# A change to a kernel

A Trainium2 kernel in raw Bass. Each change is traced through the code before it is run; then its result is given, and at the end why.

## The inputs

From the reference program:

~~~python
D_MODEL = 1024
BATCH = 1
SEQ = 512
DEPTH = 2
CONF_WIDTH = 512
CONF_KERNEL = 31
SC_WIDTH = 512
SC_KERNEL = 3
MLA_HEADS = 8
QK_NOPE = 64
QK_ROPE = 32
V_HEAD = 64
Q_LORA = 384
KV_LORA = 256
MLA_WIDTH = MLA_HEADS * V_HEAD
ROPE_THETA = 10000.0
Q_BLOCK = 128
N_BRANCH = 3
LN_EPS = 1e-5
RMS_EPS = 1e-6
DEEPNORM_ALPHA = (2 * DEPTH) ** 0.25
DEEPNORM_BETA = (8 * DEPTH) ** -0.25
ADA_SCALE = 0.5
IN_SIZES = (2 * CONF_WIDTH, CONF_WIDTH, 3 * SC_WIDTH, SC_WIDTH, Q_LORA, KV_LORA, QK_ROPE, MLA_WIDTH, N_BRANCH * D_MODEL)
D_IN = 2 * CONF_WIDTH + CONF_WIDTH + 3 * SC_WIDTH + SC_WIDTH + Q_LORA + KV_LORA + QK_ROPE + MLA_WIDTH + N_BRANCH * D_MODEL
CTX_LEN = 256
GRID_W = 64
N_MIXERS = 2
EXPAND = 2
D_INNER = EXPAND * D_MODEL
MLSTM_HEADS = 4
MLSTM_HEAD_DIM = D_INNER // MLSTM_HEADS
CHUNK = 64
CONV_K = 3
FOURIER_GROUPS = 8
FOURIER_GROUP_DIM = D_INNER // FOURIER_GROUPS
N_MLSTM_LAYERS = (DEPTH + 1) // 2
N_FOURIER_LAYERS = DEPTH // 2
EPS = 1e-6
H = MLSTM_HEADS
def setup_inputs(seed=0):
    out = dict(first_inputs(seed))
    for name, value in second_inputs(seed + 1).items():
        if name != "x":
            out[name + "_2"] = value
    return out
def setup_inputs(seed=0):
    import zlib
    import numpy as np
    out = dict(_drawn_inputs(seed))
    spreads = {}
    factors = {'b_ada': 8.0,
     'conv_a_w': 2.808,
     'conv_a_b': 8.0,
     'ln_a_g': 8.0,
     'ln_a_b': 8.0,
     'q_norm_g': 8.0,
     'kv_norm_g': 8.0,
     'w_uq': 8.0,
     'w_ukv': 4.372,
     'w_c_out': 4.558,
     'm_conv_b_2': 3.446,
     'm_b_i_2': 8.0}
    for name, (base, spread) in spreads.items():
        noise = np.random.default_rng([zlib.crc32(name.encode()), seed]).standard_normal(out[name].shape)
        drawn = base * np.exp(spread * noise) if base else spread * noise
        out[name] = __import__('jax').numpy.asarray(drawn.astype(out[name].dtype))
    for name, factor in factors.items():
        out[name] = (out[name] * factor).astype(out[name].dtype)
    return out
~~~

## The kernel

This version passes the check below. Parts that the changes do not touch are left out, as marked.

~~~python
from contextlib import ExitStack
import numpy as np
import concourse.bass as bass
from concourse import mybir
F32 = mybir.dt.float32
F32R = mybir.dt.float32r
I32 = mybir.dt.int32
ACT = mybir.ActivationFunctionType
ALU = mybir.AluOpType
AX = mybir.AxisListType.X
D = 1024
KT = D // 128
S = 512
# ... lines 14 to 17 left out
HEADS, NOPE, ROPE, VH = 8, 64, 32, 64
# ... lines 19 to 22 left out
SM_SCALE = (NOPE + ROPE) ** -0.5
# ... lines 24 to 41 left out
PER_LAYER = 87
# ... lines 43 to 65 left out
NVEC = _at
class Count:
    def __init__(self, known):
        self.n, self.at, self.known = 0, {}, known
# ... lines 70 to 77 left out
        self.at[label] = self.n
    def when(self, *label):
        return self.known[label] if self.known is not None else 1
def program(nc, io, known):
    ctx = ExitStack()
    with ctx:
        base = (nc.sbuf_base + 63) // 64 * 64
        names = [0]
        def at(offset, shape, dtype=F32):
            names[0] += 1
            return nc.alloc_sbuf_tensor_at(f"t{names[0]}_{offset}", list(shape), dtype, offset=base + offset)
# ... lines 89 to 93 left out
        R_T, R_Q, R_V, R_C = 138 * KB, 148 * KB, 180 * KB, 196 * KB
        T = 2 * KB
        x = at(R_H, [128, KT, S])
        uH, uL = at(R_U, [128, KT, S], F32R), at(R_U + 16 * KB, [128, KT, S], F32R)
        w_raw = [at(R_W + 4 * KB * i, [128, BLK]) for i in range(RING)]
        w_hi = [at(R_W + 4 * KB * (RING + i), [128, BLK], F32R) for i in range(RING)]
        w_lo = [at(R_W + 4 * KB * (2 * RING + i), [128, BLK], F32R) for i in range(RING)]
        ada_raw = [at(R_ADA + T * i, [128, S]) for i in range(2)]
        ada_row = at(136 * KB, [128, S])
        ada_first = [at(o * KB, [128, 2, S]) for o in (*range(92, 133, 4), *range(148, 164, 4), 144, *range(164, 196, 4))]
        q_lat, kv_lat = at(R_L, [128, 3, S]), at(R_L + 3 * T, [128, 2, S])
        qnH, qnL = at(R_L + 5 * T, [128, 3, S], F32R), at(R_L + 8 * T, [128, 3, S], F32R)
        knH, knL = at(R_L + 11 * T, [128, 2, S], F32R), at(R_L + 13 * T, [128, 2, S], F32R)
        PA = TAPS_A - 1
        a_pad, a_acc = at(R_L, [128, NA, PA + S]), at(R_L + 5 * T, [128, NA, S])
        aH, aL = at(R_L + 9 * T, [128, NA, S], F32R), at(R_L, [128, NA, S], F32R)
        sig = [at(R_H + (4 + i) * T, [128, S]) for i in range(4)] + [at(R_L + (13 + i) * T, [128, S]) for i in range(2)]
        bH, bL = at(R_B, [128, NA, S], F32R), at(R_B + 8 * KB, [128, NA, S], F32R)
        x_old = at(R_B, [128, KT, S])
        tmp = [at(R_T + T * i, [128, S]) for i in range(5)]
        b_pad = at(R_L + 9 * T, [128, TAPS_B - 1 + S])
        o_rows = at(R_L + 13 * T, [128, HEADS * VH])
        qf, kf = at(R_Q, [96, HEADS, S]), at(R_Q + 16 * KB, [96, HEADS, S])
        mH, mL = at(R_Q, [128, KT, S], F32R), at(R_Q + 16 * KB, [128, KT, S], F32R)
        v_tok = at(R_V, [128, 4, HEADS * VH])
        prob, prob_t = at(R_V + 8 * KB, [128, 2, S]), at(R_V + 12 * KB, [128, 2, S])
        cH, cL = at(R_V, [128, NA, S], F32R), at(R_V + 8 * KB, [128, NA, S], F32R)
        a_gate, o_t = at(R_H, [128, NA, S]), at(R_H + 8 * KB, [128, NA, S])
        rope = at(R_C, [128, S])
        ident, mask, ones = (at(R_C + T + 512 * i, [128, 128]) for i in range(3))
        vec = at(R_C + 2 * T, [128, NVEC])
        o_small = R_C + 2 * T + 4 * NVEC
        o_small += -o_small % 64
        c_in = at(o_small, [128, KT, 4])
        c_act = at(o_small + 128, [128, KT, 4])
        c_t = at(o_small + 256, [128, KT, 4])
        ada = at(o_small + 384, [128, 5, 3 * KT])
# ... lines 131 to 137 stand in the diff
        assert base + o_small <= nc.sbuf_usable_end, o_small
        banks = [ctx.enter_context(nc.psum_tensor(f"bank{i}", [128, 512], F32)) for i in range(8)]
        x_park = nc.dram_tensor("x_park", [KT, 128, S], F32, kind="Internal").ap()
        pe_done, act_done, dve_done = sem("pe_done"), sem("act_done"), sem("dve_done")
        weights_hi, weights_lo = sem("weights_hi"), sem("weights_lo")
        raw_landed = [sem(f"raw_landed{i}") for i in range(RING)]
        ada_landed = [sem(f"ada_landed{i}") for i in range(2)]
        ada_first_landed = [sem(f"ada_first_landed{i}") for i in range(ADA_PARTS)]
        ada_sums, ada_taken, gate_taken = sem("ada_sums"), sem("ada_taken"), sem("gate_taken")
        c_landed, consts_landed, pos_landed, x_landed = (sem(f"{n}_landed") for n in ("c", "consts", "pos", "x"))
        x_parked, x_back, out_stored = sem("x_parked"), sem("x_back"), sem("out_stored")
        cH2, cL2 = at(84 * KB, [128, KT, CTX], F32R), at(92 * KB, [128, KT, CTX], F32R)
        xcH, xcL = at(100 * KB, [128, NC, SEQ], F32R), at(112 * KB, [128, NC, SEQ], F32R)
        ctx_x = at(100 * KB, [128, KT, CTX])
        ctx_tmp = [at((108 + i) * KB, [128, CTX]) for i in range(5)]
        kH, kL = at(124 * KB, [128, NC, SEQ], F32R), at(136 * KB, [128, NC, SEQ], F32R)
        qH, qL = at(148 * KB, [128, NC, S], F32R), at(156 * KB, [128, NC, S], F32R)
        qcH, qcL = at(164 * KB, [128, CTX], F32R), at(165 * KB, [128, CTX], F32R)
        xm_f = [at((166 + 3 * i) * KB, [128, SEQ]) for i in range(2)]
        xmH, xmL = at(172 * KB, [128, SEQ], F32R), at(175 * KB, [128, SEQ], F32R)
        grid_pad = at(178 * KB, [128, GR + 2, GW + 2])
        line_pad = at(178 * KB + 2688, [128, CTX + 2])
        c_acc = [at((182 + 3 * i) * KB, [128, SEQ]) for i in range(2)]
        gate_w = at(188 * KB, [128, 3 * NC, 128], F32R)
        c_sig = at(194 * KB, [128, SEQ])
        g_in, g_z, g_e, g_lf, g_one = (at((84 + 3 * i) * KB, [128, SEQ]) for i in range(5))
        g_F = [at((99 + 3 * i) * KB, [128, SEQ]) for i in range(2)]
        g_M = [at((105 + 3 * i) * KB, [128, SEQ]) for i in range(2)]
        g_m = [at((111 + 3 * i) * KB, [128, SEQ]) for i in range(2)]
        g_Mb = at(117 * KB, [128, SEQ])
        xm_t = at(84 * KB, [128, NC, SEQ])
        y_a = at(84 * KB, [128, NC, S])
        vH, vL = at(96 * KB, [128, 6, DH], F32R), at(108 * KB, [128, 6, DH], F32R)
# ... lines 171 to 201 left out
        s_parked, xc_low = sem("s_parked"), sem("xc_low")
        xm_back, xc_back, s_back = sem("xm_back"), sem("xc_back"), sem("s_back")
        A_ORDER = [("x", 0, 0), ("gates", 0), ("x", 0, 1), ("x", 0, 2), ("x", 0, 3)]
        for h in range(MH):
            A_ORDER += [("x", h + 1, 0)] if h + 1 < MH else []
            A_ORDER += [("q", h, 0), ("q", h, 1), ("k", h, 0), ("k", h, 1)]
            A_ORDER += [("gates", h + 1)] + [("x", h + 1, c) for c in (1, 2, 3)] if h + 1 < MH else []
        AB = {key: BASE_A + i for i, key in enumerate(A_ORDER)}
        def B_Z(h): return BASE_B + PER_HEAD_B * h
        def B_W(h): return BASE_B + PER_HEAD_B * h + 8
        def B_FU(g): return BASE_F + (4 * g - 2 if g else 0)
        def B_FZ(g): return BASE_F + 4 * g + (4 if g + 1 < FG else 2)
        B_FO = BASE_F + 4 * FG
        F_BANK = (2, 3, 7)
        S_BANK = ((4, 5), (0, 2))
        V_BANK = (6, 7, 2, 3, 6, 7)
        W_BANK = (0, 1, 6, 7)
        GQ, GK, GV = 0, NC, 2 * NC
        cp, ca, cd = (Count(known and known[i]) for i in range(3))
        p, a, d = cp.mark, ca.mark, cd.mark
        P, A, Dn = cp.when, ca.when, cd.when
        def V(name, l=0, j=0, n=1):
            return vec[:, VEC[name, l] + j:VEC[name, l] + j + n]
        block = ctx.enter_context(nc.Block())
        def B_QL(l): return PER_LAYER * l
        def B_KVL(l): return PER_LAYER * l + 3
        def B_KR(l): return PER_LAYER * l + 5
        def B_UQ(l): return PER_LAYER * l + 6
        def B_UKV(l): return PER_LAYER * l + 9
        def B_A(l): return PER_LAYER * l + 11
        def B_B(l): return PER_LAYER * l + 19
        def B_AG(l): return PER_LAYER * l + 35
        def B_CG(l): return PER_LAYER * l + 39
# ... lines 235 to 241 stand in the diff
            return g * 16 + n if l == 0 else 96 + g * 8 + n // 2
        @block.sync
        def _(sp):
            sp.dma_start(c_in[:], io["c_cols"]).then_inc(c_landed, 16)
            sp.dma_start(vec[:], io["vectors"]).then_inc(consts_landed, 16)
            sp.dma_start(ident[:], io["ident"]).then_inc(consts_landed, 16)
            sp.dma_start(mask[:], io["causal"]).then_inc(consts_landed, 16)
            for k in range(1, 16, 2):
                sp.dma_start(ada_first[k][:], io["w_ada"][2 * k:2 * k + 2].rearrange("t p c -> p t c"))\
                    .then_inc(ada_first_landed[k // 4], 16)
            for r in range(RING):
                sp.dma_start(w_raw[r][:], io["blocks"][r]).then_inc(raw_landed[r], 16)
            for k in range(2):
                sp.dma_start(ada_raw[k][:], io["w_ada"][48 + k]).then_inc(ada_landed[k], 16)
            def load_block(b, slot):
                sp.wait_ge(weights_lo, b + 1)
                sp.dma_start(w_raw[slot][:], io["blocks"][b + RING]).then_inc(raw_landed[slot], 16)
            def load_two_groups(i, l, ahead=2):
                for j in range(24):
                    load_block(i * 24 + (PER_LAYER * l + j), j % RING)
                    for n in range(16):
                        k = ada_block(l, j // 12, n)
                        if ADA_STEPS[n] == j % 12 and (l == 0 or n % 2) and (ahead or k < 96 + 14):
                            sp.wait_ge(ada_sums, i * 32 + (96 * l + 16 * (j // 12) + n + 1))
                            sp.dma_start(ada_raw[k % 2][:], io["w_ada"][i * (32 if l == 0 else 16) + (48 + k + 2)])\
                                .then_inc(ada_landed[k % 2], 16)
            for l in range(L1):
                groups = ADA_PARTS // 2 - (l == L1 - 1)
                with sp.Fori(0, groups) as i:
                    load_two_groups(i, l)
                if l == L1 - 1:
                    load_two_groups(groups, l, ahead=0)
# ... lines 274 to 298 left out
        def _(act):
# ... lines 300 to 310 left out
            for k in range(0, 16, 2):
                first_ada(k)
                if k == 0:
                    act.dma_start(tmp[0][:].bitcast(I32), io["positions"].partition_broadcast(128)).then_inc(pos_landed, 16)
                    act.wait_ge(c_landed, 16)
                    act.activation(c_t[:], c_in[:], ACT.Tanh, scale=0.5).then_inc(act_done, a("c_tanh"))
# ... lines 317 to 330 left out
            def layer_out(l, j):
                act.wait_ge(dve_done, Dn(l, "x_norm", j))
                act.activation(x[:, j, :], x[:, j, :], ACT.Identity, bias=V("ln_b", l, j), scale=V("ln_g", l, j))\
# ... lines 334 to 346 left out
            def norm_std(cols, n, label, tmp=tmp, bank=3):
                act.wait_ge(pe_done, P(*label, "sq", n - 1))
                act.activation(tmp[2][:, 0:cols], banks[bank][:, 0:cols], ACT.Sqrt, bias=eps_rms[:], scale=1.0 / (128 * n))\
# ... lines 350 to 353 left out
            for l in range(L1):
# ... lines 355 to 366 left out
                def evac(dst, bank, label, step, func=ACT.Copy, **kw):
                    act.wait_ge(pe_done, P(*label))
                    act.activation(dst, bank, func, **kw).then_inc(act_done, a(*label))
                    if step is not None:
                        split_to(step + 1 + RING)
                def square(dst, src, label, j, free):
                    if free is not None:
                        act.wait_ge(pe_done, P(*free))
                    act.wait_ge(act_done, A(l, label, j))
                    act.activation(dst, src, ACT.Square).then_inc(act_done, a(l, label + "_sq", j))
                for j in range(3):
                    evac(q_lat[:, j, :], banks[(0, 1, 4)[j]][:], (l, "q_lat", j), B_QL(l) + j)
                for j in range(3):
                    square(tmp[j % 2][:], q_lat[:, j, :], "q_lat", j, (l, "q_sq", j - 2) if j >= 2 else None)
                evac(kv_lat[:, 0, :], banks[1][:], (l, "kv_lat", 0), B_KVL(l))
                act.wait_ge(pe_done, P(l, "q_sq", 2))
                act.activation(tmp[2][:], banks[2][:], ACT.Sqrt, bias=eps_rms[:], scale=1.0 / QL).then_inc(act_done, a(l, "q_std"))
                evac(kv_lat[:, 1, :], banks[0][:], (l, "kv_lat", 1), B_KVL(l) + 1)
                for j in range(2):
                    square(tmp[j % 2][:], kv_lat[:, j, :], "kv_lat", j, None)
                for j in range(3):
                    act.wait_ge(dve_done, Dn(l, "qn", j))
                    act.activation(qnH[:, j, :], q_lat[:, j, :], ACT.Copy).then_inc(act_done, a(l, "qnH", j))
                act.wait_ge(pe_done, P(l, "k_rope"))
                split_to(B_KR(l) + 1 + RING)
                act.wait_ge(pe_done, P(l, "kv_sq", 1))
                act.activation(tmp[0][:], banks[2][:], ACT.Sqrt, bias=eps_rms[:], scale=1.0 / KVL).then_inc(act_done, a(l, "kv_std"))
                for h in range(HEADS):
                    evac(qf[0:NOPE, h, :], banks[Q_BANK[h % 4]][0:NOPE, :], (l, "q", h), None)
                    if h == 2:
                        for j in range(2):
                            act.wait_ge(dve_done, Dn(l, "kn", j))
                            act.activation(knH[:, j, :], kv_lat[:, j, :], ACT.Copy).then_inc(act_done, a(l, "knH", j))
                    if h in (2, 5, 7):
                        split_to(B_UQ(l) + RING + (h + 1) * 3 // 8)
                for h in range(HEADS):
                    evac(kf[0:NOPE, h, :], banks[KV_BANK[h % 2]][0:NOPE, :], (l, "k", h), None)
# ... lines 404 to 419 stand in the diff
                    n = (i + 1) * 128
                    act.wait_ge(pe_done, P(l, "probs_t", u))
                    if u >= 2:
                        act.wait_ge(pe_done, P(l, "pv", u - 2))
                    act.activation(prob_t[:, u % 2, 0:n], banks[5][:, 0:n], ACT.Copy).then_inc(act_done, a(l, "probs_t", u))
                    unit[0] += 1
                def o_turn(i):
                    act.wait_ge(pe_done, P(l, "o_t", i))
                    if l:
                        act.wait_ge(x_parked, 16 * KT)
                    act.activation(o_t[:, :, i * 128:(i + 1) * 128], banks[5][:].rearrange("p (c q) -> p c q", c=NA),
# ... lines 431 to 439 stand in the diff
                            if unit[0] > 1 and unit[0] % HEADS == 1:
                                o_turn(unit[0] // HEADS - 1)
                            probs_unit()
                for j in range(NA):
                    def mid(j=j):
                        act.wait_ge(pe_done, P(l, "a2", j))
                        if j >= 2:
                            act.wait_ge(dve_done, Dn(l, "a", j - 2))
                        act.activation(tmp[j % 2][:], banks[0][:], ACT.Tanh, scale=0.5).then_inc(act_done, a(l, "a2", j))
                        split_to(B_A(l) + 2 * j + 1 + RING)
                    units(2 * j, mid)
                    def mid(j=j):
                        act.wait_ge(pe_done, P(l, "a1", j))
                        split_to(B_A(l) + 2 * j + 2 + RING)
                    units(2 * j + 1, mid)
                for j in range(NA):
                    for k, name in enumerate(("xb", "gc", "gb", "bg")):
                        def mid(j=j, k=k, name=name):
                            act.wait_ge(pe_done, P(l, name, j))
                            if name == "xb":
                                if j:
                                    act.wait_ge(dve_done, Dn(l, "bc", j - 1))
                                act.activation(tmp[2][:], banks[k % 2][:], ACT.Copy).then_inc(act_done, a(l, "xb", j))
                            if name == "bg":
                                if j == 0:
                                    act.wait_ge(dve_done, Dn(l, "a", NA - 1))
                                else:
                                    act.wait_ge(dve_done, Dn(l, "bsilu", j - 1))
                                act.activation(tmp[0][:], banks[k % 2][:], ACT.Tanh, scale=0.5).then_inc(act_done, a(l, "bg", j))
                            split_to(B_B(l) + 4 * j + k + 1 + RING)
                        units(8 + 4 * j + k, mid)
                    act.wait_ge(dve_done, Dn(l, "b", j))
                    act.activation(bH[:, j, :], tmp[1][:], ACT.Copy).then_inc(act_done, a(l, "bH", j))
                for j in range(NA):
                    def mid(j=j):
# ... lines 475 to 479 left out
                        act.activation(tmp[0][:], banks[j % 2][:], ACT.Tanh, scale=0.5).then_inc(act_done, a(l, "ag", j))
                        split_to(B_AG(l) + j + 1 + RING)
                    units(24 + j, mid)
                for j in range(NA):
# ... lines 484 to 488 left out
                    act.activation(tmp[0][:], banks[j % 2][:], ACT.Tanh, scale=0.5).then_inc(act_done, a(l, "cg", j))
# ... lines 490 to 495 left out
                    act.activation(cH[:, j, :], tmp[1][:], ACT.Copy, scale=0.5).then_inc(act_done, a(l, "cH", j))
                def merge_gate(j, k):
# ... lines 498 to 503 left out
                    act.activation(sig[3 * c + k][:], banks[(3 * c + k) % 2][:], ACT.Tanh, scale=0.5)\
# ... lines 505 to 515 left out
                act.activation(tmp[2][:], banks[3][:], ACT.Sqrt, bias=eps_ln[:], scale=1.0 / WA).then_inc(act_done, a(l, "a_std"))
                merge_gate(0, 1)
                for j in range(NA):
# ... lines 519 to 521 left out
                    act.activation(a_acc[:, j, :], a_acc[:, j, :], ACT.Identity, bias=V("ln_a_b", l, j), scale=V("ln_a_g", l, j))\
                        .then_inc(act_done, a(l, "a_affine", j))
                    act.wait_ge(act_done, A(l, "a_affine", j))
                    act.activation(tmp[j % 2][:], a_acc[:, j, :], ACT.Tanh, scale=0.5).then_inc(act_done, a(l, "a_tanh", j))
                merge_gate(0, 2)
                for j in range(NA):
                    act.wait_ge(dve_done, Dn(l, "a_out", j))
                    act.activation(aH[:, j, :], a_acc[:, j, :], ACT.Copy, scale=0.25).then_inc(act_done, a(l, "aH", j))
                    if j:
                        merge_gate(1, j - 1)
                for q in range(4):
# ... lines 533 to 536 left out
                    for c in range(2):
# ... lines 538 to 542 left out
                        act.activation(mH[:, j, :], sig[3 * c][:], ACT.Copy, scale=0.5).then_inc(act_done, a(l, "mH", j))
                for j in range(KT):
# ... lines 545 to 549 left out
                    act.activation(tmp[j % 2][:], banks[j % 2][:], ACT.Copy, scale=ada[:, l, 2 * KT + j:2 * KT + j + 1])\
# ... lines 551 to 579 left out
                act.activation(tmp[2][:], banks[3][:], ACT.Sqrt, bias=eps_ln[:], scale=1.0 / D).then_inc(act_done, a(l, "x_std"))
# ... lines 581 to 608 left out
            def pads(h, c):
                n, b = NC * h + c, xm_f[c % 2]
                act.wait_ge(dve_done, Dn("conv", *divmod(n - 1, NC)) if n else Dn("frames"))
# ... lines 612 to 614 left out
            def xc_tanh(h, c):
                act.wait_ge(dve_done, Dn("conv", h, c))
# ... lines 617 to 635 left out
            for h in range(MH):
# ... lines 637 to 652 left out
                for e in range(NC):
                    act.wait_ge(pe_done, P("k", h, e))
                    act.activation(kH[:, e, CTX:], banks[e % 2][:], ACT.Copy, scale=DH ** -0.5).then_inc(act_done, a("kH", h, e))
                    act.activation(kH[:, e, 0:CTX], banks[2 + e % 2][:, 0:CTX], ACT.Copy, scale=DH ** -0.5).then_inc(act_done, a("kcH", h, e))
# ... lines 657 to 685 left out
            act.activation(m_cols[:, :, 2:4, :], m_cols[:, :, 2:4, :], ACT.Exp, scale=-1.0).then_inc(act_done, a("guard"))
# ... lines 687 to 700 left out
            for h in range(MH):
# ... lines 702 to 727 left out
                def o_tanh(i):
                    act.wait_ge(pe_done, P("o", h, i))
                    act.wait_ge(dve_done, Dn("ya", *divmod(NC * h + i - 1, NC)) if h or i else Dn("m_cols"))
                    act.activation(t2[0][:], banks[0][:], ACT.Tanh, scale=0.5).then_inc(act_done, a("o", h, i))
                    split_to(B_Z(h) + 2 * i + 1 + RING)
                def z_tanh(i):
                    act.wait_ge(pe_done, P("z", h, i))
                    act.activation(t2[1][:], banks[1][:], ACT.Tanh, scale=0.5).then_inc(act_done, a("z", h, i))
# ... lines 736 to 742 left out
                def y_high(c):
# ... lines 744 to 746 left out
                    act.activation(yH[:, c, :], t2[2 + c % 2][:], ACT.Copy, scale=0.25).then_inc(act_done, a("yH", h, c))
# ... lines 748 to 803 left out
            def fz_evac(g):
# ... lines 805 to 807 left out
                act.activation(f_b[:], banks[5][:, 0:HP], ACT.Copy, scale=V("not_first")).then_inc(act_done, a("f_b", g))
                for c in range(2):
# ... lines 810 to 812 left out
                    act.activation(f_s[c][:], banks[c][:], ACT.Tanh, scale=0.5).then_inc(act_done, a("fz", g, c))
                    split_to(B_FZ(g) + c + 1 + RING)
            def fy_high(g):
                for c in range(2):
                    act.wait_ge(dve_done, Dn("fy", g, c))
                    act.activation(fyH[:, 2 * g + c, :], f_s[c][:], ACT.Copy, scale=0.5).then_inc(act_done, a("fyH", g, c))
# ... lines 819 to 837 left out
        def _(dve):
# ... lines 839 to 848 left out
            def low_of(scale, dst, src, hi, *label):
                dve.scalar_tensor_tensor(dst, src, scale, hi.bitcast(F32), ALU.mult, ALU.subtract).then_inc(dve_done, d(*label))
# ... lines 851 to 874 left out
            def products(block):
                l, at = divmod(block, PER_LAYER)
                while made[0] < 16 * ADA_PARTS * (l + 1):
                    g, n = divmod(made[0] - 16 * ADA_PARTS * l, 16)
                    if 12 * g + ADA_STEPS[n] > at:
                        break
                    k = ada_block(l, g, n)
                    which, tile = (n // 8, n % 8) if l == 0 else (n % 2, n // 2)
                    _, col, _ = ADA_PAIR[l][which]
                    acc, src, c = ada_acc[g % 2][which], ada_raw[k % 2], c_act[:, tile, col:col + 1]
                    dve.wait_ge(ada_landed[k % 2], 16 * (k // 2 + 1))
                    if tile == 0:
                        dve.wait_ge(ada_taken, 2 + max(6 * l + g - 1, 0))
                        dve.tensor_scalar(acc[:], src[:], c, None, ALU.mult).then_inc(ada_sums, 1)
                    else:
                        dve.wait_ge(ada_sums, made[0] - (l and 1))
                        dve.scalar_tensor_tensor(acc[:], src[:], c, acc[:], ALU.mult, ALU.add).then_inc(ada_sums, 1)
                    made[0] += 1
# ... lines 893 to 936 left out
            def norm_recip(cols, label, tmp=tmp):
                wa(*label, "std")
                dve.reciprocal(tmp[2][:, 0:cols], tmp[2][:, 0:cols]).then_inc(dve_done, d())
# ... lines 940 to 955 left out
            for l in range(L1):
# ... lines 957 to 975 left out
                products(B_QL(l) + 1)
                if l == 0:
                    wd()
                    first_ada_part(4)
                    products(B_QL(l) + 2)
                    first_ada_part(5)
                products(B_QL(l) + 3)
                wa(l, "q_std")
                dve.reciprocal(tmp[2][:], tmp[2][:]).then_inc(dve_done, d(l, "q_rstd"))
# ... lines 985 to 991 left out
                    cd.also("first_gate")
                for j in range(3):
                    wa(l, "qnH", j)
                    low(qnL[:, j, :], q_lat[:, j, :], qnH[:, j, :], l, "qnL", j)
                products(B_KR(l))
                def rotate(dst, bank, *label):
                    wd()
                    dve.tensor_tensor(tmp[3][64:96, :], bank[64:96, :], rope[64:96, :], ALU.mult).then_inc(dve_done, d())
                    dve.tensor_tensor(tmp[4][64:96, :], bank[96:128, :], rope[96:128, :], ALU.mult).then_inc(dve_done, d())
                    wd()
                    dve.tensor_tensor(dst, tmp[3][64:96, :], tmp[4][64:96, :], ALU.add).then_inc(dve_done, d(*label))
                wp(l, "k_rope")
                rotate(tmp[2][64:96, :], banks[1], l, "k_rope")
                for h in range(HEADS):
                    wp(l, "q", h)
                    rotate(qf[64:96, h, :], banks[Q_BANK[h % 4]], l, "q_pe", h)
                    if h == 1:
                        wa(l, "kv_std")
                        dve.reciprocal(tmp[0][:], tmp[0][:]).then_inc(dve_done, d())
                        wd()
                        for j in range(2):
                            dve.scalar_tensor_tensor(kv_lat[:, j, :], kv_lat[:, j, :], V("kv_norm_g", l, j), tmp[0][:],
                                                     ALU.mult, ALU.mult).then_inc(dve_done, d(l, "kn", j))
                    if h == 3:
                        for j in range(2):
                            wa(l, "knH", j)
                            low(knL[:, j, :], kv_lat[:, j, :], knH[:, j, :], l, "knL", j)
                    if h % 2 and h > 1:
                        products(B_UQ(l) + h // 2 - 1)
                for h in range(HEADS):
                    dve.tensor_copy(kf[64:96, h, :], tmp[2][64:96, :]).then_inc(dve_done, d(l, "k_pe", h))
                wp(l, "v", 3)
# ... lines 1024 to 1033 stand in the diff
                    dve.tensor_tensor(s[:, i * 128:(i + 1) * 128], s[:, i * 128:(i + 1) * 128], mask[:], ALU.add).then_inc(dve_done, d())
                    wd()
                    dve.tensor_reduce(mx[:, u % 2:u % 2 + 1], s[:, 0:(i + 1) * 128], AX, ALU.max).then_inc(dve_done, d())
                    wd()
                    dve.tensor_scalar(nb[:, u % 2:u % 2 + 1], mx[:, u % 2:u % 2 + 1], -SM_SCALE, None, ALU.mult)\
                        .then_inc(dve_done, d(l, "nmax", u))
                def o_unit(u):
# ... lines 1041 to 1047 stand in the diff
                    dve.tensor_scalar(o_rows[:, h * VH:(h + 1) * VH],
                                      banks[6 if u % 2 else 2][:, 0:VH], ri[:, u % 2:u % 2 + 1], None, ALU.mult)\
                        .then_inc(dve_done, d(l, "o", u))
                def conv_a(n):
                    while n and conv[0] < conv_ready[0] * TAPS_A:
                        j, k = conv[0] // TAPS_A, conv[0] % TAPS_A
                        src = a_pad[:, j, k:k + S]
                        if k == 0:
                            wd()
                            dve.tensor_scalar(a_acc[:, j, :], src, V("conv_a_w", l, j * TAPS_A), V("conv_a_b", l, j),
                                              ALU.mult, ALU.add).then_inc(dve_done, d(l, "tap", j, 0))
                        else:
                            wd(l, "tap", j, k - 1)
                            dve.scalar_tensor_tensor(a_acc[:, j, :], src, V("conv_a_w", l, j * TAPS_A + k), a_acc[:, j, :],
                                                     ALU.mult, ALU.add).then_inc(dve_done, d(l, "tap", j, k))
                        conv[0] += 1
# ... lines 1064 to 1072 stand in the diff
                            middle()
                        if n and unit[0]:
                            o_unit(unit[0] - 1)
                        if n:
                            unit[0] += 1
                for j in range(NA):
                    units(2 * j, lambda: None)
                    def mid(j=j):
                        wa(l, "a2", j)
                        wp(l, "a1", j)
                        twice_sigmoid_times(a_pad[:, j, PA:PA + S], tmp[j % 2][:], banks[1][:], l, "a", j)
                        conv_ready[0] += 1
                    units(2 * j + 1, mid)
                for j in range(NA):
                    units(8 + 4 * j, lambda: None)
                    def mid(j=j):
                        wa(l, "xb", j)
                        wp(l, "gc", j)
                        wd()
                        if j == 0:
                            dve.memset(b_pad[:, 0:TAPS_B - 1], 0.0).then_inc(dve_done, d())
                        dve.tensor_tensor(b_pad[:, TAPS_B - 1:], tmp[2][:], banks[1][:], ALU.mult).then_inc(dve_done, d(l, "bp", j))
                        wd()
                        if j == 0:
                            wp(l, "v", 3)
                        else:
                            wa(l, "bH", j - 1)
                        w = lambda k: V("conv_b_w", l, TAPS_B * j + k)
                        dve.tensor_scalar(tmp[2][:], b_pad[:, 0:S], w(0), None, ALU.mult).then_inc(dve_done, d())
                        for k in (1, 2):
                            wd()
                            dve.scalar_tensor_tensor(tmp[2][:], b_pad[:, k:k + S], w(k), tmp[2][:], ALU.mult, ALU.add).then_inc(dve_done, d())
                    units(9 + 4 * j, mid)
# ... lines 1106 to 1129 left out
                products(B_CG(l) + 1)
                conv_a(NA * TAPS_A)
                assert conv[0] == NA * TAPS_A
                for j in range(NA):
                    products(B_CG(l) + j + 1)
# ... lines 1135 to 1148 left out
                dve.reciprocal(tmp[2][:], tmp[2][:]).then_inc(dve_done, d())
# ... lines 1150 to 1152 left out
                products(B_Y(l) + 1)
# ... lines 1154 to 1158 left out
                for j in range(NA):
                    products(B_Y(l) + 2 + j)
                    wa(l, "aH", j)
                    low_of(0.25, aL[:, j, :], a_acc[:, j, :], aH[:, j, :], l, "aL", j)
                for j in range(KT):
                    c = 3 * (j % 2)
                    products(B_Y(l) + 9 * (j // 2) + (9 if j % 2 else 4))
# ... lines 1166 to 1205 left out
                dve.reciprocal(tmp[2][:], tmp[2][:]).then_inc(dve_done, d())
# ... lines 1207 to 1220 left out
            def conv(h, c, first=0, last=12):
# ... lines 1222 to 1241 left out
                if last == len(order):
                    cd.also("conv", h, c)
# ... lines 1244 to 1261 left out
            for c in range(NC):
                conv(0, c)
# ... lines 1264 to 1266 left out
            for h in range(MH):
# ... lines 1268 to 1270 left out
                for e in range(NC):
# ... lines 1272 to 1275 left out
                    if h + 1 < MH:
                        conv(h + 1, 0, 3 * e, 3 * e + 3)
# ... lines 1278 to 1284 left out
                if h + 1 < MH:
                    spread_gates(h + 1)
                    xm_parts(h + 1, 1)
                    for c in (1, 2, 3):
                        conv(h + 1, c)
# ... lines 1290 to 1337 left out
            def weigh(h, i):
# ... lines 1339 to 1354 left out
                dve.reciprocal(den[:, 0:2], den[:, 0:2]).then_inc(dve_done, d())
# ... lines 1356 to 1366 left out
            for h in range(MH):
# ... lines 1368 to 1430 left out
                dve.reciprocal(h_sd[:], h_sd[:]).then_inc(dve_done, d())
# ... lines 1432 to 1494 left out
            dve.reciprocal(f_rstd[:], f_rstd[:]).then_inc(dve_done, d())
# ... lines 1496 to 1500 left out
        def _(pe):
# ... lines 1502 to 1577 left out
            for l in range(L1):
# ... lines 1579 to 1589 left out
                if l == 0:
                    gate_columns(5)
                pe.wait_ge(act_done, A(l, "kv_lat", 0))
                u_chunk(banks[1], B_KR(l), (l, "k_rope"))
                pe.wait_ge(act_done, A(l, "q_std"))
                for j in range(2):
                    pe.wait_ge(act_done, A(l, "kv_lat_sq", j))
                    sum_rows(banks[2], tmp[j % 2][:], 2, j, (l, "kv_sq", j))
                pe.wait_ge(dve_done, Dn(l, "qnL", 2))
                for h in range(HEADS):
                    if h >= 4:
                        pe.wait_ge(act_done, A(l, "q", h - 4))
                        pe.wait_ge(dve_done, Dn(l, "q_pe", h - 4))
                    elif h < 2:
                        pe.wait_ge(dve_done, Dn(l, "k_rope"))
                        pe.wait_ge(act_done, A(l, "kv_lat", 1))
                    tiles = [(B_UQ(l) + (3 * h + k) // 8, (3 * h + k) % 8, qnH[:, k, :], qnL[:, k, :]) for k in range(3)]
                    ends = [B_UQ(l) + i for i in range(3) if 3 * h <= 8 * i + 7 < 3 * h + 3]
                    chunk(banks[Q_BANK[h % 4]][:], tiles, (l, "q", h), ends)
                pe.wait_ge(dve_done, Dn(l, "knL", 1))
                b = B_UKV(l)
                for h in range(HEADS):
                    if h == 0:
                        pe.wait_ge(dve_done, Dn(l, "k_rope"))
                    if h >= 2:
                        pe.wait_ge(act_done, A(l, "k", h - 2))
                    chunk(banks[KV_BANK[h % 2]][:], [(b + k, h, knH[:, k, :], knL[:, k, :]) for k in range(2)], (l, "k", h))
                for t in range(4):
                    pe.wait_ge(act_done, A(l, "v", t - 2) if t >= 2 else A(l, "k", 6 + t))
                    for k in range(2):
                        vh, vl = (w[(b + k) % RING][:].rearrange("p (h c) -> p h c", h=HEADS)[:, :, NOPE:] for w in (w_hi, w_lo))
                        xh, xl = knH[:, k, t * 128:(t + 1) * 128], knL[:, k, t * 128:(t + 1) * 128]
                        mm = product(banks[KV_BANK[t % 2]][:], xh, xl, vh, vl, k == 0, k == 1)
# ... lines 1623 to 1631 stand in the diff
                        pe.wait_ge(dve_done, Dn(l, "k_pe", HEADS - 1))
                    if u >= 2:
                        pe.wait_ge(act_done, A(l, "exp", u - 2))
                    pe.matmul(banks[3 + u % 2][:, 0:(i + 1) * 128], qf[:, h, i * 128:(i + 1) * 128],
                              kf[:, h, 0:(i + 1) * 128], start=True, stop=True).then_inc(pe_done, p(l, "s", u))
                def pv_unit(u):
                    i, h = UNITS[u]
                    pe.wait_ge(act_done, A(l, "probs_t", u))
                    if u >= 2:
                        pe.wait_ge(dve_done, Dn(l, "o", u - 2))
                    for t in range(i + 1):
                        mm = pe.matmul(banks[6 if u % 2 else 2][:, 0:VH], prob_t[:, u % 2, t * 128:(t + 1) * 128],
                                       v_tok[:, t, h * VH:(h + 1) * VH], start=(t == 0), stop=(t == i))
                    mm.then_inc(pe_done, p(l, "pv", u))
                def turn_unit(u):
                    i, h = UNITS[u]
                    if u:
                        pe.wait_ge(act_done, A(l, "probs_t", u - 1))
                    pe.wait_ge(act_done, A(l, "exp", u))
                    for t in range(i + 1):
                        mm = pe.transpose(banks[5][:, t * 128:(t + 1) * 128], prob[:, u % 2, t * 128:(t + 1) * 128], ident[:])
                    mm.then_inc(pe_done, p(l, "probs_t", u))
                def turn_outputs(i):
                    pe.wait_ge(dve_done, Dn(l, "o", 8 * i + 7))
                    pe.wait_ge(act_done, A(l, "probs_t", min(8 * i + 8, 31)))
                    for c in range(NA):
                        mm = pe.transpose(banks[5][:, c * 128:(c + 1) * 128], o_rows[:, c * 128:(c + 1) * 128], ident[:])
# ... lines 1659 to 1667 stand in the diff
                            u = unit[0]
                            tile_done = u > 1 and u % HEADS == 1
                            if tile_done:
                                turn_outputs(u // HEADS - 1)
                            if u:
                                pv_unit(u - 1)
                            if tile_done:
                                pe.wait_ge(act_done, A(l, "o_t", u // HEADS - 1))
                            turn_unit(u)
                            unit[0] += 1
                for j in range(NA):
                    def mid(j=j):
# ... lines 1680 to 1686 stand in the diff
                        if j:
                            pe.wait_ge(dve_done, Dn(l, "a", j - 1))
                        u_chunk(banks[1], B_A(l) + 2 * j + 1, (l, "a1", j))
                    units(2 * j + 1, mid)
                for j in range(NA):
                    for k, name in enumerate(("xb", "gc", "gb", "bg")):
                        def mid(j=j, k=k, name=name):
                            if name == "xb":
                                if j:
                                    pe.wait_ge(dve_done, Dn(l, "bc", j - 1))
                                else:
                                    pe.wait_ge(act_done, A(l, "a2", NA - 1))
                            if name == "gc":
                                pe.wait_ge(dve_done, Dn(l, "bsilu", j - 1) if j else Dn(l, "a", NA - 1))
                            if name == "gb":
                                pe.wait_ge(act_done, A(l, "xb", j))
                            if name == "bg":
                                pe.wait_ge(dve_done, Dn(l, "bp", j))
                            u_chunk(banks[k % 2], B_B(l) + 4 * j + k, (l, name, j))
                        units(8 + 4 * j + k, mid)
                for j in range(NA):
                    def mid(j=j):
                        if j >= 2:
                            pe.wait_ge(dve_done, Dn(l, "ag", j - 2))
                        else:
                            pe.wait_ge(dve_done, Dn(l, ("bc", "bsilu")[j], NA - 1))
                        u_chunk(banks[j % 2], B_AG(l) + j, (l, "ag", j))
                    units(24 + j, mid)
                pv_unit(31)
                for j in range(NA):
                    pe.wait_ge(dve_done, Dn(l, "csilu_", j - 2) if j >= 2 else Dn(l, "ag", 2 + j))
                    u_chunk(banks[j % 2], B_CG(l) + j, (l, "cg", j))
                    if j == 0:
# ... lines 1720 to 1733 left out
                for j in range(NA):
                    pe.wait_ge(act_done, A(l, "a_sq", j))
                    if j == 0:
                        pe.wait_ge(act_done, A(l, "exp", 30))
# ... lines 1738 to 2202 left out
~~~

## The check

Each version is built for the chip and then run in the instruction-level simulator with its race detector on. The run must end, and the outputs must be finite and agree with the reference within bounds. A version can fail by a data race, a semaphore race, a deadlock, NaN or inf, wrong values, a read of memory that it has not written, or a refusal by the build. The simulator fills memory that was never written with NaN and refuses most reads of bytes that still belong to an earlier tile. The race detector takes semaphore waits and drains, with what follows from them, as order. Queue order serves between TensorE's matmuls and transposes, except in the row-tile case below; on another engine it does not order a compute instruction's write after an earlier compute instruction's read, whatever the distance. It also counts as data races, when nothing orders them, two engines on one PSUM bank and 32-partition quadrant, reads included; two matmuls from different row tiles of one tiling mode into one bank and quadrant; and two Pool instructions in which different Q7 cores both read or both write the same 16 partitions, the cores being counted from each operand's start partition. A wait on an engine's compute instruction covers its earlier compute instructions. Most reads of SBUF or PSUM bytes last written under another tensor's name are refused, padding included.

## Change 1, to the kernel above

~~~diff
--- before.py
+++ after.py
@@ -131,7 +131,8 @@
         o_small += 384 + 480 + 32
         eps_ln, eps_rms = at(o_small, [128, 1]), at(o_small + 32, [128, 1])
         scale1 = at(o_small + 64, [128, 2, KT])
-        mx, nb, rs, ri = (at(o_small + 128 + 32 * i, [128, 2]) for i in range(4))
+        mx, nb, ri = (at(o_small + 128 + 32 * i, [128, 2]) for i in range(3))
+        rs = at(o_small + 224, [128, 4])
         o_small += 256
         ada_acc = [[at(o + T * k, [128, S]) for k in range(2)] for o in (R_ADA + 2 * T, o_small)]
         o_small += 2 * T
@@ -235,7 +236,7 @@
         def B_Y(l): return PER_LAYER * l + 43
         def B_O(l): return PER_LAYER * l + 79
         UNITS = [(i, h) for i in range(4) for h in range(HEADS)]
-        def units_of(step): return 1 if step < 24 else 2 if step < 28 else 0
+        def units_of(step): return 0 if step == 0 else 1 if step < 23 else 2 if step < 28 else 0
         ADA_PAIR = [[(1, 0, 1), (3, 1, 4)], [(2, 1, 2), (2, 2, 3)]]
         ADA_STEPS = sorted([*range(12), *range(0, 12, 3)])
         def ada_block(l, g, n):
@@ -404,16 +405,19 @@
                 for t in range(4):
                     evac(v_tok[:, t, :], banks[KV_BANK[t % 2]][:], (l, "v", t), None)
                 split_to(B_UKV(l) + 2 + RING)
-                unit = [0]
+                unit, scored = [0], [0]
                 def exp_unit():
-                    u = unit[0]
+                    u = scored[0]
+                    if u == len(UNITS):
+                        return
+                    scored[0] += 1
                     i, h = UNITS[u]
                     n = (i + 1) * 128
                     act.wait_ge(dve_done, Dn(l, "nmax", u))
                     if u >= 2:
                         act.wait_ge(pe_done, P(l, "probs_t", u - 2))
                     act.activation(prob[:, u % 2, 0:n], banks[3 + u % 2][:, 0:n], ACT.Exp, bias=nb[:, u % 2:u % 2 + 1],
-                                   scale=SM_SCALE, accum_out=rs[:, u % 2:u % 2 + 1]).then_inc(act_done, a(l, "exp", u))
+                                   scale=SM_SCALE, accum_out=rs[:, u % 4:u % 4 + 1]).then_inc(act_done, a(l, "exp", u))
                 def probs_unit():
                     u = unit[0]
                     i, h = UNITS[u]
@@ -431,9 +435,12 @@
                                    ACT.Copy).then_inc(act_done, a(l, "o_t", i))
                 def units(step, middle):
                     n = units_of(step)
+                    if step == 0:
+                        middle()
+                        exp_unit()
+                        return
                     for k in range(max(n, 1)):
-                        if n:
-                            exp_unit()
+                        exp_unit()
                         if k == 0:
                             middle()
                         if n:
@@ -1024,10 +1031,13 @@
                 wd()
                 dve.memset(a_pad[:, :, 0:PA], 0.0).then_inc(dve_done, d(l, "a_zero"))
                 products(B_UKV(l) + 2)
-                unit, conv = [0], [0]
+                unit, scored, conv = [0], [0], [0]
                 conv_ready = [0]
                 def max_unit():
-                    u = unit[0]
+                    u = scored[0]
+                    if u == len(UNITS):
+                        return
+                    scored[0] += 1
                     i, h = UNITS[u]
                     s = banks[3 + u % 2]
                     wp(l, "s", u)
@@ -1041,7 +1051,7 @@
                     i, h = UNITS[u]
                     wp(l, "pv", u)
                     wa(l, "exp", u)
-                    dve.reciprocal(ri[:, u % 2:u % 2 + 1], rs[:, u % 2:u % 2 + 1]).then_inc(dve_done, d(l, "rsum", u))
+                    dve.reciprocal(ri[:, u % 2:u % 2 + 1], rs[:, u % 4:u % 4 + 1]).then_inc(dve_done, d(l, "rsum", u))
                     wd()
                     if i and h == 0:
                         wp(l, "o_t", i - 1)
@@ -1064,9 +1074,13 @@
                         n -= 1
                 def units(step, middle):
                     n = units_of(step)
+                    if step == 0:
+                        middle()
+                        max_unit()
+                        products(B_A(l) + 1)
+                        return
                     for k in range(max(n, 1)):
-                        if n:
-                            max_unit()
+                        max_unit()
                         if k == 0:
                             conv_a(CONV_RATE)
                             products(B_A(l) + step + 1)
@@ -1623,9 +1637,12 @@
                     mm.then_inc(pe_done, p(l, "v", t))
                 cp.also("block", b)
                 cp.also("block", b + 1)
-                unit = [0]
+                unit, scored = [0], [0]
                 def score_unit():
-                    u = unit[0]
+                    u = scored[0]
+                    if u == len(UNITS):
+                        return
+                    scored[0] += 1
                     i, h = UNITS[u]
                     if u == 0:
                         pe.wait_ge(act_done, A(l, "v", 3))
@@ -1659,9 +1676,12 @@
                     mm.then_inc(pe_done, p(l, "o_t", i))
                 def units(step, middle):
                     n = units_of(step)
+                    if step == 0:
+                        middle()
+                        score_unit()
+                        return
                     for k in range(max(n, 1)):
-                        if n:
-                            score_unit()
+                        score_unit()
                         if k == 0:
                             middle()
                         if n:
@@ -1680,7 +1700,7 @@
                         if j:
                             pe.wait_ge(act_done, A(l, "a2", j - 1))
                         else:
-                            pe.wait_ge(act_done, A(l, "v", 2))
+                            pe.wait_ge(dve_done, Dn(l, "q_pe", 5))
                         u_chunk(banks[0], B_A(l) + 2 * j, (l, "a2", j))
                     units(2 * j, mid)
                     def mid(j=j):
~~~

### Trace

1. Hunks, in order.
- Tiles: `mx, nb, ri` stay `[128, 2]`; `rs` becomes `[128, 4]` at `o_small + 224`.
- `units_of`: step 0 gives 0, steps 1–22 give 1, steps 23–27 give 2.
- ACT `exp_unit`: own counter `scored`, returns at 32, accumulates into `rs[:, u % 4]`.
- ACT `units`: step 0 is the middle, then one exp; later trips call `exp_unit` always.
- DVE `max_unit`: the same counter; the reciprocal reads `rs` at `u % 4`.
- DVE `units`: step 0 is middle, max, products.
- PE `score_unit`: the same counter; `units` is reshaped likewise.
- PE a2 middle, j = 0: `A(l, "v", 2)` becomes `Dn(l, "q_pe", 5)`, before a write of bank 0.

2. Tiles. With three names at stride 32, `mx` is at +128, `nb` at +160, `ri` at +192. `rs` occupies +224 to +240, below the next tile at +256. No overlap and no growth.

3. Counts. Steps run 0–7, 8–23, 24–27. Units: 0 + 22 + 5·2 = 32. Step 0 scores unit 0. The trip that handles unit u scores u + 1: unit 0 with score 1, unit 15 with score 16, unit 30 with score 31. The trip for unit 31 finds `scored` at 32 and returns on all three engines. `pv_unit(31)` still follows the loops on PE. The three counters agree.

4. Does scoring ahead overwrite a live score bank? `score_unit` for u + 1 writes `banks[3 + (u + 1) % 2]` and waits for `A(l, "exp", u - 1)`, the last reader of that bank. DVE finished there before `nmax` u − 1, which that exp waited for. Unit 2 waits for exp 0, unit 31 for exp 29. Later, bank 3 waits for `A(l, "exp", 30)`, an even unit in bank 3, as before.

5. Does `nb` with two slots survive? `max_unit` for u + 1 overwrites the slot read by exp u − 1. It first does `wp(l, "s", u)` for its own unit, and that score waited for exp u − 1. The order follows through PE. `mx` is DVE only, with `wd()` between the score add and the reduce, so the read two units back is finished. `ri` is separated likewise by the `wd()` in each `o_unit`.

6. `rs`. In the trip for unit u, ACT issues exp u + 1 while DVE may still be reading `rs` for u − 1 in `o_unit`. Modulo 2 these would share a column; modulo 4 they are two apart. The column of u + 1 was last read for u − 3. Exp u + 1 waits for `nmax` u + 1, issued after the `o_unit` of u − 2 in the previous trip, and a wait covers earlier instructions. For u = 3: exp 4 writes column 0, and the reciprocal of unit 0 was issued in trip 1, before max 4 in trip 3. Closed. Both index expressions changed together.

7. `prob` and `prob_t`. Exp u + 1 waits for `probs_t` u − 1, the transpose that last read its slot. That transpose is in PE's trip u − 1, before score u + 1. `probs_unit` keeps its wait for `pv` u − 2.

8. Can the new order make a cycle? PE trip u: score u + 1 (needs exp u − 1, from ACT trip u − 2), middle, pv u − 1, turn u (needs exp u, from ACT trip u − 1). ACT trip u: exp u + 1 (needs max u + 1), middle, `probs_unit` u. DVE trip u: max u + 1 (needs score u + 1), middle, `o_unit` u − 1 (needs pv u − 1). Every dependence points to an earlier place or an earlier trip. At u = 9, `turn_outputs(0)` needs o 7 from DVE trip 8 and probs_t 8 from ACT trip 8; DVE's `o_unit(8)` waits for o_t 0, which PE issues first. At step 0, PE issues a2 then score 0, ACT takes a2 then exp 0, and DVE waits for score 0 and then runs `products(B_A(l) + 1)`. The earlier `products(B_UKV(l) + 2)` already reaches block number B_A, so the a2 weights do not depend on the later call.

9. Step 0 on ACT now writes `tmp[0]` by the a2 Tanh before exp 0 and its DVE wait. Could DVE still be reading `tmp[0]`? Its last readers are the two `kn` products, and ACT waited for `kn` before `knH`. PE's read in `kv_sq` is covered by ACT's wait before `kv_std`. The dropped `conv_a` at step 0 did nothing, since `conv_ready` was 0.

10. Bank 0 at step 0. Score 0, with its waits for `v` 3 and `k_pe` 7, used to precede a2. Now only `q_pe` 5 is explicit. Which late readers does bank 0 have? `Q_BANK` and `KV_BANK` are left out. The printed waits narrow them. The q chunks for h < 2 wait for `k_rope` (bank 1, DVE) and `kv_lat` 1 (bank 0, ACT), which points to banks 0 and 1 as the first two q banks. Their last users are heads 4 and 5, and `q_pe` 5 covers both on DVE. ACT's reads of q 4 to 7 are covered because PE waited for `A(l, "v", 1)` before v 3, and ACT evacuates every q before that.

11. Could the removed wait on `v` 2 have guarded bank 0? `k` head 0 starts after `knL` 1, which DVE issues at h == 3, before `q_pe` 4. Nothing there waits for q heads 4 to 7, whose readers may still be in their banks. So the key and value banks must be apart from the four q banks for the passing version to be free of a PSUM conflict; if bank 0 is a q bank, `v` 2 does not sit in it. The old wait was also redundant behind score 0's wait for `v` 3. This agrees with the new wait, though the tables stay unseen. The Trainium skill's PSUM page makes any two engines on one bank and quadrant at once a collision, so a table that put a reader covered by no wait in bank 0 would be a race.

12. The a1 middle on bank 1 comes after score 0 and 1, so `v` 3 and `k_pe` 7 stand before it; the latter covers every `q_pe`. Pv into banks 2 and 6 and transposes into bank 5 also stay behind score 0.

13. Weighing: counters, slots and cross-engine order all close on printed lines. The riskiest new access is the a2 matmul into bank 0 ahead of score 0. `Dn(l, "q_pe", 5)`, with the earlier wait on `v` 1, closes it, given the bank placement the surrounding waits imply. The forecast is a pass; the residual risk is a PSUM race there.

Verdict before the run: it passes the check (chance of passing: 80 in 100).

### Result

The version passed the check.

## Why change 1 passed

A near version failed with a data race:

~~~text
PsumBankConflict: PSUM bank conflict (core 0): PE WRITE(bank0) and the earlier DVE READ(bank0) both use PSUM bank 0, partitions 64-95, and nothing orders them: the earlier instruction is DVE instruction #713 and engine PE is only synchronized with DVE instructions through #712.
Prior Instruction I-6642 : DVE TensorTensor wait:S[dve_done]>=606 out=[dt.float32@t62_147456_110_set+32768:[[512, 32], [1, 512]]] in=[dt.float32@bank0_set+32768:[[512, 32], [1, 512]], dt.float32@t77_200704_125_set+32768:[[512, 32], [1, 512]]] op=AluOpType.mult  update:S[dve_done]++1
[cut]
~~~

From that version to this one:

~~~diff
--- before.py
+++ after.py
@@ -1078,4 +1078,5 @@
                         middle()
                         max_unit()
+                        products(B_A(l) + 1)
                         return
                     for k in range(max(n, 1)):
@@ -1700,5 +1701,5 @@
                             pe.wait_ge(act_done, A(l, "a2", j - 1))
                         else:
-                            pe.wait_ge(act_done, A(l, "v", 2))
+                            pe.wait_ge(dve_done, Dn(l, "q_pe", 5))
                         u_chunk(banks[0], B_A(l) + 2 * j, (l, "a2", j))
                     units(2 * j, mid)
~~~

The weakest place is step 0. Every engine's `units` now runs `middle()` before unit 0 is scored, so PE's a2 matmul writes `banks[0]` ahead of `score_unit`. In the kernel before the change, score 0 came first, and its waits on `A(l, "v", 3)` and `Dn(l, "k_pe", HEADS - 1)` covered every earlier `rotate` on DVE.

The near version kept `A(l, "v", 2)` before a2. That orders PE behind ACT and what ACT had waited for, which here did not include the DVE read in the message. The latest DVE instruction that PE's printed waits name before that point is `knL` 1 (the `k_rope` wait printed after it names an earlier one), which DVE issues at `h == 3`, before heads 4 to 7 are rotated. The message names a DVE multiply reading bank 0, partitions 64-95, as #713, with PE synchronized only through #712. This fits the first multiply in `rotate`, likely for head 4; the message does not name the head.

This version waits on `Dn(l, "q_pe", 5)`, which covers the rotations of heads 4 and 5. ACT's evacuations stay covered because PE waited on `A(l, "v", 1)` before v 3.

The deciding rule, from the message and the PSUM skill page, is that two engines on one bank and quadrant must be ordered. The added `products(B_A(l) + 1)` concerns the ada sums, not this pair; its absence alone was not run.

On a chip. No chip run of this version is shown, and a pass in the simulator leaves that open.

The trace in hindsight. Step 10 decided it, with step 11: PE's other printed DVE waits before a2 stop short of `q_pe` 4, and `Dn(l, "q_pe", 5)` closes the gap. Recounted: units 0 + 22 + 5·2 = 32; `rs` occupies +224 to +240 below +256; exp 4 reuses column 0 after the reciprocal of unit 0.

Steps 10 and 11 inferred `Q_BANK` and `KV_BANK`, which are left out. The near message confirms that a late DVE read uses bank 0 in partitions 64-95, consistent with bank 0 being a q bank. The pass supports the chosen wait under the simulator; the full tables remain unseen.

To carry over. When a PSUM write is moved ahead of the instruction whose waits covered it, list every engine that last read that bank and check that PE still waits on each one, directly or through an instruction that had itself waited for that read, since a wait on ACT's evacuation does not order DVE's read of the same bank unless ACT had waited for it.
